# A change to a kernel

A Trainium2 kernel in Tile for eight cores. Each change is traced through the code before it is run; then its result is given, and at the end why.

## The inputs

From the reference program:

~~~python
D_MODEL = 1024
BATCH = 1
SEQ = 512
DEPTH = 1
D_RNN = 1024
RNN_BLOCKS = 4
RNN_BW = D_RNN // RNN_BLOCKS
CONV_W = 4
LRU_C = 8.0
ATT_GROUPS = ((128, 1), (512, 4), (2048, 16))
N_GROUPS = len(ATT_GROUPS)
ATT_HEADS = 8
ATT_HEAD_DIM = 64
ATT_W = ATT_HEADS * ATT_HEAD_DIM
ATT_BLOCK = 128
OFF_XR = 0
OFF_YR = OFF_XR + D_RNN
OFF_Q = OFF_YR + D_RNN
OFF_K = OFF_Q + N_GROUPS * ATT_W
OFF_V = OFF_K + N_GROUPS * ATT_W
OFF_GA = OFF_V + N_GROUPS * ATT_W
OFF_GB = OFF_GA + D_MODEL
N_IN = OFF_GB + D_MODEL
N_EXPERTS = 32
TOP_K = 4
D_FF = D_MODEL
SWIGLU_ALPHA = 1.702
SWIGLU_LIMIT = 7.0
MOE_BLOCK = 128
PLE_DIM = 256
ALPHA = (2.0 * DEPTH) ** 0.25
BETA = (8.0 * DEPTH) ** -0.25
LN_EPS = 1e-5
kernel_name = 'hybrid_rglru_dilated_attn_moe_deepnorm'
_first_inputs = setup_float32
_narrow_inputs = setup_float32
~~~

The reference program's inputs, by name, type and shape, before any split over the cores:

~~~text
x: bfloat16 [1, 512, 1024]
p: bfloat16 [1, 1, 512, 256]
w_in: bfloat16 [1, 1024, 8704]
conv_w: bfloat16 [1, 4, 1024]
conv_b: bfloat16 [1, 1024]
w_rg: bfloat16 [1, 4, 256, 256]
b_rg: bfloat16 [1, 1024]
w_ig: bfloat16 [1, 4, 256, 256]
b_ig: bfloat16 [1, 1024]
lru_lambda: bfloat16 [1, 1024]
w_rnn_out: bfloat16 [1, 1024, 1024]
w_att_out: bfloat16 [1, 512, 1024]
w_out: bfloat16 [1, 1024, 1024]
ln1_g: bfloat16 [1, 1024]
ln1_b: bfloat16 [1, 1024]
w_router: bfloat16 [1, 1024, 32]
b_router: bfloat16 [1, 32]
w_gate: bfloat16 [1, 32, 1024, 1024]
b_gate: bfloat16 [1, 32, 1024]
w_up: bfloat16 [1, 32, 1024, 1024]
b_up: bfloat16 [1, 32, 1024]
w_down: bfloat16 [1, 32, 1024, 1024]
b_down: bfloat16 [1, 32, 1024]
ln2_g: bfloat16 [1, 1024]
ln2_b: bfloat16 [1, 1024]
w_ple: bfloat16 [1, 256, 1024]
w_ple_gate: bfloat16 [1, 1024, 1024]
b_ple_gate: bfloat16 [1, 1024]
ln3_g: bfloat16 [1, 1024]
ln3_b: bfloat16 [1, 1024]
~~~

## The kernel

This version passes the check below.

~~~python
from contextlib import ExitStack
import numpy as np
import ml_dtypes
import concourse.bass as bass
from concourse import mybir
BF = mybir.dt.bfloat16
I32 = mybir.dt.int32
F32 = mybir.dt.float32
ACT = mybir.ActivationFunctionType
ALU = mybir.AluOpType
AX = mybir.AxisListType
ALPHA = 2.0 ** 0.25
EPS = 1e-5
GROUPS = [list(range(8))]
NEG = -1.0e30
OFF_YR, OFF_Q, OFF_K, OFF_V, OFF_GA, OFF_GB = 1024, 2048, 3584, 5120, 6656, 7680
WBUFS = 16
INFLIGHT = 4
NWARM = 10
CAP = 48
ALL = ("core_a", "core_b", "hbm")
def input_shard_spec():
    return {
        "p": (None, None, ALL, None),
        "conv_w": (None, None, ("core_a", "core_b")),
        "conv_b": (None, ("core_a", "core_b")),
        "w_rg": (None, ("core_a", "core_b"), None, "hbm"),
        "w_ig": (None, ("core_a", "core_b"), None, "hbm"),
        "b_rg": (None, ALL),
        "b_ig": (None, ALL),
        "lru_lambda": (None, ALL),
        "w_gate": (None, ALL, None, None),
        "w_up": (None, ALL, None, None),
        "w_down": (None, ALL, None, None),
        "b_gate": (None, ALL, None),
        "b_up": (None, ALL, None),
    }
def _constants():
    i = np.arange(128)
    cols = {}
    cols["ident"] = np.eye(128)
    cols["tri"] = (i[:, None] < i[None, :]).astype(np.float32)
    cols["ones"] = np.ones((128, 128))
    cols["iota"] = np.tile(i[None, :], (128, 1))
    sel = np.zeros((128, 4, 64))
    for b in range(4):
        for a in range(16):
            sel[a::16, b, b * 16 + a] = 1.0
    cols["sel"] = sel.reshape(128, 256)
    cols["pair"] = 0.5 * (i[:, None] % 64 == i[None, :] % 64)
    causal = i[:, None] >= i[None, :]
    cols["m2"] = np.where(causal & ((i[:, None] - i[None, :]) % 4 == 0), 0.0, NEG)
    return cols
def kernel(tc, ins, outs):
    nc = tc.nc
    pid = nc.partition_id()
    cols = _constants()
    offs, pos = {}, 0
    for k_, v_ in cols.items():
        offs[k_] = (pos, v_.shape[1])
        pos += v_.shape[1]
    table = nc.inline_tensor(np.concatenate(list(cols.values()), 1).astype(ml_dtypes.bfloat16))
    with ExitStack() as es:
        cp = es.enter_context(tc.tile_pool(name="cp", bufs=1))
        wp = es.enter_context(tc.tile_pool(name="wp", bufs=WBUFS))
        ex = es.enter_context(tc.tile_pool(name="ex", bufs=1))
        mix = tc.tile_pool(name="mix", bufs=1)
        mx = mix.__enter__()
        ps = tc.tile_pool(name="ps", bufs=4, space=bass.MemoryType.PSUM)
        pp = ps.__enter__()
        def c(name):
            o, n = offs[name]
            return consts[:, o:o + n]
        def f2k(name):
            return mx.tile([128, 512], F32, name=name, tag="f2k", bufs=6)
        def mmt():
            return pp.tile([128, 512], F32, name="mm")
        def tpt():
            return pp.tile([128, 1024], BF, name="tp", tag="mm")
        consts = cp.tile([128, pos], BF, name="consts")
        ident = consts[:, 0:128]
        xs = [mx.tile([128, 1024], BF, name=f"xs{r}", tag="f2k", bufs=6) for r in range(4)]
        x_v = ins["x"][0].rearrange("(i r) d -> i r d", r=4)
        w_in = ins["w_in"][0]
        def load_cols(dst, off, n, eng):
            eng.dma_start(out=dst, in_=w_in[:, bass.ds(off, n)].rearrange("(k p) c -> p k c", p=128))
        vrow = ex.tile([128, 128], BF, name="vrow")
        warm = mx.tile([128, 512], BF, name="warm", tag="f2k", bufs=6)
        nc.vector.memset(warm[:], 0.0)
        vrow2 = mx.tile([128, 128], BF, name="vrow2")
        nc.vector.memset(vrow2[:], 0.0)
        nc.vector.memset(vrow[:], 0.0)
        nc.scalar.dma_start(out=ident, in_=table[:, 0:128])
        for r in range(4):
            nc.sync.dma_start(out=xs[r][:], in_=x_v[:, r, :])
        nc.scalar.copy(warm[0:1, 0:1], warm[0:1, 1:2])
        nc.scalar.dma_start(out=vrow2[0:8, :], in_=ins["conv_w"][0].rearrange("k (h p) -> (k h) p", p=128))
        nc.scalar.dma_start(out=vrow2[8:10, :], in_=ins["conv_b"][:, :].rearrange("o (h p) -> (o h) p", p=128))
        nc.gpsimd.dma_start(out=vrow2[10:11, :], in_=ins["b_rg"][:, :])
        nc.gpsimd.dma_start(out=vrow2[11:12, :], in_=ins["b_ig"][:, :])
        nc.gpsimd.dma_start(out=vrow2[12:13, :], in_=ins["lru_lambda"][:, :])
        wxr = mx.tile([128, 8, 256], BF, name="wxr")
        wq01 = mx.tile([128, 8, 128], BF, name="wq01", tag="wz", bufs=3)
        wk01 = mx.tile([128, 8, 128], BF, name="wk01", tag="wz", bufs=3)
        wyr = mx.tile([128, 8, 128], BF, name="wyr", tag="wz", bufs=3)
        wqk2 = mx.tile([128, 8, 128], BF, name="wqk2")
        wv = mx.tile([128, 8, 192], BF, name="wv")
        wga = mx.tile([128, 8, 128], BF, name="wga")
        wgb = mx.tile([128, 8, 128], BF, name="wgb")
        wrg = mx.tile([128, 2, 128], BF, name="wrg")
        wig = mx.tile([128, 2, 128], BF, name="wig")
        load_cols(wxr, (pid // 2) * 256, 256, nc.sync)
        for g in range(2):
            load_cols(wq01[:, :, g * 64:(g + 1) * 64], OFF_Q + g * 512 + pid * 64, 64, nc.sync)
        for g in range(2):
            load_cols(wk01[:, :, g * 64:(g + 1) * 64], OFF_K + g * 512 + pid * 64, 64, nc.sync)
        load_cols(wqk2[:, :, 0:64], OFF_Q + 2 * 512 + pid * 64, 64, nc.sync)
        load_cols(wqk2[:, :, 64:128], OFF_K + 2 * 512 + pid * 64, 64, nc.sync)
        nc.sync.dma_start(out=consts[:, 128:], in_=table[:, 128:])
        nc.gpsimd.dma_start(out=wrg[:], in_=ins["w_rg"][0, 0].rearrange("(k p) c -> p k c", p=128))
        nc.gpsimd.dma_start(out=wig[:], in_=ins["w_ig"][0, 0].rearrange("(k p) c -> p k c", p=128))
        for g in range(3):
            load_cols(wv[:, :, g * 64:(g + 1) * 64], OFF_V + g * 512 + pid * 64, 64, nc.sync)
        load_cols(wga, OFF_GA + pid * 128, 128, nc.sync)
        load_cols(wyr, OFF_YR + pid * 128, 128, nc.sync)
        load_cols(wgb, OFF_GB + pid * 128, 128, nc.sync)
        nc.gpsimd.dma_start(out=vrow[0:32, :], in_=ins["b_gate"][0].rearrange("e (j p) -> (e j) p", p=128))
        nc.gpsimd.dma_start(out=vrow[32:64, :], in_=ins["b_up"][0].rearrange("e (j p) -> (e j) p", p=128))
        flight = []
        def piece(dst, src):
            d = nc.sync.dma_start(out=dst, in_=src)
            if len(flight) >= INFLIGHT:
                tc.add_manual_dep(d.ins, flight[-INFLIGHT].ins.name,
                                  mybir.DependencyInfo(mybir.DependencyClass.Sync, mybir.DependencyReason.DATA),
                                  reason="bulk loads in flight")
            flight.append(d)
        def half(src, q):
            w = wp.tile([128, 8, 512], BF, name="w")
            v = src[:, q * 512:(q + 1) * 512].rearrange("(k p) n -> p k n", p=128)
            for k in range(0, 8, 2):
                piece(w[:, k:k + 2, :], v[:, k:k + 2, :])
            return w
        def big(src):
            return [half(src, q) for q in range(2)]
        def cols_of(w, k, j):
            return w[j // 4][:, k, (j % 4) * 128:(j % 4 + 1) * 128]
        w_rnn = big(ins["w_rnn_out"][0])
        w_att = wp.tile([128, 4, 1024], BF, name="w")
        for b in range(4):
            piece(w_att[:, b, :], ins["w_att_out"][0].rearrange("(r b a) n -> b r a n", r=8, b=4)[b])
        w_out = big(ins["w_out"][0])
        xr = mx.tile([128, 2, 515], BF, name="xr")
        k0 = mx.tile([128, 512], BF, name="k0")
        k1 = mx.tile([128, 512], BF, name="k1")
        nc.vector.memset(xr[:, :, 0:3], 0.0)
        nc.vector.memset(k0[64:128, :], 0.0)
        nc.vector.memset(k1[0:64, :], 0.0)
        m0 = mx.tile([128, 4, 512], BF, name="m0")
        m1 = mx.tile([128, 128], BF, name="m1")
        nc.gpsimd.memset(m0[:], 0.0)
        nc.gpsimd.memset(m1[:], 0.0)
        fill = nc.gpsimd.to_reg(NEG)
        for r in range(4):
            mv_ = m0[:, r, :].rearrange("p (r j) -> p r j", r=4)
            nc.gpsimd.affine_select(mv_, mv_, [[-1, 4], [-4, 128]], ALU.is_ge, fill, base=r, channel_multiplier=4)
            nc.gpsimd.affine_select(mv_, mv_, [[1, 4], [4, 128]], ALU.is_ge, fill, base=128 - r, channel_multiplier=-4)
        nc.gpsimd.affine_select(m1[:], m1[:], [[-1, 128]], ALU.is_ge, fill, base=0, channel_multiplier=1)
        def own_tokens(dst, src, eng):
            for q in range(2):
                eng.dma_start(out=dst[q * 64:(q + 1) * 64, :], in_=src[:, q * 512:(q + 1) * 512])
        x_own = mx.tile([128, 512], BF, name="x_own")
        own_tokens(x_own, ins["x"][0, bass.ds(pid * 64, 64), :], nc.gpsimd)
        def vec_rows(pool, nm):
            tl = pool.tile([128, 512], BF, name=nm)
            own_tokens(tl, ins[nm][:, :].to_broadcast([64, 1024]), nc.gpsimd)
            return tl
        ln1 = (vec_rows(mx, "ln1_g"), vec_rows(mx, "ln1_b"))
        wr = ex.tile([128, 8, 32], BF, name="wr")
        nc.gpsimd.dma_start(out=wr[:], in_=ins["w_router"][0].rearrange("(k p) e -> p k e", p=128))
        br = ex.tile([1, 32], BF, name="br")
        nc.gpsimd.dma_start(out=br[:], in_=ins["b_router"][:, :])
        mhalf = ex.tile([128, 1], F32, name="mhalf")
        nc.vector.memset(mhalf[:], -0.5)
        quarter = mx.tile([128, 1], F32, name="quarter")
        nc.vector.memset(quarter[:], 0.25)
        ew = [[], [], [], []]
        def load_gate_up(e):
            g_, u_ = ins["w_gate"][0, e], ins["w_up"][0, e]
            g0, u0 = half(g_, 0), half(u_, 0)
            ew[e] += [[g0, half(g_, 1)], [u0, half(u_, 1)]]
        load_gate_up(0)
        load_gate_up(1)
        ew[0].append(big(ins["w_down"][0, 0]))
        vec = mx.tile([128, 13], F32, name="vec")
        sm = mx.tile([128, 8], F32, name="sm")
        diag = mx.tile([128, 8, 128], BF, name="diag")
        xT = mx.tile([128, 8, 512], BF, name="xT")
        xc = mx.tile([128, 2, 512], BF, name="xc")
        qA = mx.tile([128, 512], BF, name="qA")
        qC = mx.tile([64, 512], BF, name="qC")
        k2 = mx.tile([64, 512], BF, name="k2")
        vv = mx.tile([128, 4, 192], BF, name="vv")
        sg = mx.tile([128, 2, 512], BF, name="sg")
        hp = mx.tile([128, 512], BF, name="hp")
        oT = mx.tile([64, 512], BF, name="oT")
        oT_v = oT[:].rearrange("p (i r) -> p r i", r=4)
        def dil(tl, r):
            return tl.rearrange("p (i r) -> p r i", r=4)[:, r, :]
        def zmm(out, wt):
            for k in range(8):
                nc.tensor.matmul(out, lhsT=wt[:, k, :], rhs=xT[:, k, :], start=(k == 0), stop=(k == 7))
        front = tc.manual_schedule(engines={mybir.EngineType.PE, mybir.EngineType.Pool})
        front.__enter__()
        pw = mmt()
        for i in range(NWARM):
            nc.tensor.matmul(pw[:], lhsT=warm[:, 0:128], rhs=warm[:], start=True, stop=True)
        for r in range(4):
            tp = tpt()
            for k in range(8):
                nc.tensor.transpose(tp[:, k * 128:(k + 1) * 128], xs[r][:, k * 128:(k + 1) * 128], ident)
            for h, cp_ in ((0, nc.vector.tensor_copy), (1, nc.scalar.copy)):
                cp_(xT[:, h * 4:(h + 1) * 4, :].rearrange("p k (i r) -> p k r i", r=4)[:, :, r, :],
                    tp[:, h * 512:(h + 1) * 512].rearrange("p (k i) -> p k i", k=4))
        for h in range(2):
            pz = mmt()
            zmm(pz[:], wxr[:, :, h * 128:(h + 1) * 128])
            nc.scalar.copy(xr[:, h, 3:515], pz[:])
        pz = mmt()
        zmm(pz[:], wq01)
        nc.vector.tensor_copy(qA[:], pz[:])
        tp = tpt()
        nc.tensor.transpose(tp[:, 0:128], vrow2[:], ident)
        nc.vector.tensor_copy(vec[:], tp[:, 0:13])
        for q in range(8):
            nc.vector.tensor_scalar(diag[:, q, :], ident, vec[:, q:q + 1], None, ALU.mult)
        pz = mmt()
        zmm(pz[:], wk01)
        nc.vector.tensor_copy(k0[0:64, :], pz[0:64, :])
        nc.vector.tensor_copy(k1[64:128, :], pz[64:128, :])
        for h in range(2):
            pz = mmt()
            for k in range(4):
                nc.tensor.matmul(pz[:], lhsT=diag[:, 2 * k + h, :], rhs=xr[:, h, k:k + 512], start=(k == 0), stop=(k == 3))
            nc.scalar.activation(xc[:, h, :], pz[:], ACT.Identity, bias=vec[:, 8 + h:9 + h])
        lam = vec[:, 12:13]
        nc.scalar.activation(sm[:, 0:1], lam, ACT.Abs)
        nc.scalar.activation(sm[:, 1:2], sm[:, 0:1], ACT.Exp, scale=-1.0)
        nc.scalar.activation(sm[:, 2:3], sm[:, 1:2], ACT.Ln, bias=1.0)
        nc.vector.tensor_scalar(sm[:, 3:4], lam, -1.0, 0.0, ALU.mult, ALU.max)
        nc.vector.tensor_add(sm[:, 4:5], sm[:, 2:3], sm[:, 3:4])
        nc.vector.tensor_scalar(sm[:, 5:6], sm[:, 4:5], -4.0, None, ALU.mult)
        nc.vector.tensor_scalar(sm[:, 6:8], vec[:, 10:12], 0.5, None, ALU.mult)
        pz = mmt()
        zmm(pz[:], wqk2)
        nc.vector.tensor_copy(qC[:], pz[0:64, :])
        nc.vector.tensor_copy(k2[:], pz[64:128, :])
        sc = {}
        def scores(r):
            s = sc[r] = pp.tile([128, 1024], F32, name="s", bufs=2)
            nc.tensor.matmul(s[:, 0:512], lhsT=ident, rhs=m0[:, r, :], start=True, stop=False)
            nc.tensor.matmul(s[:, 0:512], lhsT=dil(qA[:], r), rhs=k0[:].rearrange("p (j r) -> p r j", r=4), start=False, stop=True)
            nc.tensor.matmul(s[:, 512:640], lhsT=ident, rhs=m1[:], start=True, stop=False)
            nc.tensor.matmul(s[:, 512:640], lhsT=dil(qA[:], r), rhs=dil(k1[:], r), start=False, stop=True)
            nc.tensor.matmul(s[:, 640:768], lhsT=ident, rhs=c("m2"), start=True, stop=False)
            nc.tensor.matmul(s[:, 640:768], lhsT=dil(qC[:], r), rhs=dil(k2[:], r), start=False, stop=True)
            st = mx.tile([128, 4], F32, name="st", bufs=2)
            nc.vector.tensor_reduce(st[:, 0:1], s[:, 0:768], AX.X, ALU.max)
            nc.vector.tensor_scalar(st[:, 1:2], st[:, 0:1], -0.125, None, ALU.mult)
            pe = mx.tile([128, 768], BF, name="pe", tag="wz", bufs=3)
            nc.scalar.activation(pe[:], s[:, 0:768], ACT.Exp, bias=st[:, 1:2], scale=0.125, accum_out=st[:, 2:3])
            nc.vector.reciprocal(st[:, 3:4], st[:, 2:3])
            nc.vector.tensor_scalar(pe[:], pe[:], st[:, 3:4], None, ALU.mult)
            sc[r] = pe
        def probs_T(r):
            tp = tpt()
            for j in range(6):
                nc.tensor.transpose(tp[:, j * 128:(j + 1) * 128], sc[r][:, j * 128:(j + 1) * 128], ident)
            pt = mx.tile([128, 768], BF, name="pt", tag="wz", bufs=3)
            nc.scalar.copy(pt[:], tp[:, 0:768])
            sc[r] = pt
        def attend(r):
            po = mmt()
            for j in range(6):
                lv = vv[:, j, 0:64] if j < 4 else vv[:, r, (j - 3) * 64:(j - 2) * 64]
                nc.tensor.matmul(po[0:64, 0:128], lhsT=lv, rhs=sc[r][:, j * 128:(j + 1) * 128], start=(j == 0), stop=(j == 5))
            nc.vector.tensor_copy(oT_v[:, r, :], po[0:64, 0:128])
        def merge_gate(i, w):
            pz = mmt()
            zmm(pz[:], w)
            nc.scalar.activation(sg[:, i, :], pz[:], ACT.Tanh, scale=0.5)
            nc.vector.tensor_scalar(sg[:, i, :], sg[:, i, :], 0.5, 0.5, ALU.mult, ALU.add)
        def heat(t, n):
            for i in range(n):
                nc.tensor.matmul(t[:, 0:512], lhsT=ident, rhs=consts[:, 0:512], start=True, stop=True)
        scores(0)
        th = []
        for i, w in enumerate((wrg, wig)):
            pz = mmt()
            for h in range(2):
                nc.tensor.matmul(pz[:], lhsT=w[:, h, :], rhs=xc[:, h, :], start=(h == 0), stop=(h == 1))
            t_ = f2k(f"th{i}")
            nc.scalar.activation(t_[:], pz[:], ACT.Tanh, bias=sm[:, 6 + i:7 + i], scale=0.5)
            th.append(t_)
        a_t, bx = th
        nc.scalar.activation(a_t[:], a_t[:], ACT.Exp, bias=sm[:, 5:6], scale=sm[:, 5:6])
        a2 = f2k("a2")
        nc.vector.tensor_mul(a2[:], a_t[:], a_t[:])
        nc.scalar.activation(a2[:], a2[:], ACT.Sqrt, bias=quarter[:], scale=-0.25)
        scores(1)
        for h in range(2):
            pz = mmt()
            for r2 in range(2):
                for k in range(8):
                    nc.tensor.matmul(pz[:, r2 * 192:(r2 + 1) * 192], lhsT=dil(xT[:, k, :], 2 * h + r2), rhs=wv[:, k, :],
                                     start=(k == 0), stop=(k == 7))
            nc.scalar.copy(vv[:, 2 * h:2 * h + 2, :].rearrange("p r d -> p (r d)"), pz[:, 0:384])
        nc.vector.scalar_tensor_tensor(bx[:], bx[:], 1.0, xc[:, bass.ds(pid % 2, 1), :].rearrange("p o t -> p (o t)"),
                                       ALU.add, ALU.mult)
        probs_T(0)
        merge_gate(0, wga)
        scores(2)
        attend(0)
        probs_T(1)
        nc.vector.tensor_mul(bx[:], bx[:], a2[:])
        hh = f2k("hh")
        nc.vector.tensor_tensor_scan(hh[:], a_t[:], bx[:], 0.0, ALU.mult, ALU.add)
        pz = mmt()
        zmm(pz[:], wyr)
        yr = f2k("yr")
        y2 = f2k("y2")
        G0 = 0.7978845608028654
        nc.scalar.copy(yr[:], pz[:])
        nc.scalar.activation(y2[:], pz[:], ACT.Square)
        scores(3)
        attend(1)
        probs_T(2)
        nc.vector.tensor_scalar(y2[:], y2[:], 0.044715 * G0, G0, ALU.mult, ALU.add)
        nc.vector.tensor_mul(y2[:], y2[:], yr[:])
        nc.scalar.activation(y2[:], y2[:], ACT.Tanh)
        nc.vector.scalar_tensor_tensor(y2[:], y2[:], 1.0, yr[:], ALU.add, ALU.mult)
        nc.vector.scalar_tensor_tensor(hp[:], y2[:], 0.5, hh[:], ALU.mult, ALU.mult)
        merge_gate(1, wgb)
        attend(2)
        probs_T(3)
        ht = pp.tile([128, 1024], F32, name="s", bufs=2)
        heat(ht, 3)
        attend(3)
        g_all = mx.tile([128, 2, 8, 64], BF, name="g_all")
        h_all = mx.tile([128, 8, 64], BF, name="h_all")
        o_all = mx.tile([128, 4, 64], BF, name="o_all")
        with tc.collective(replica_groups=GROUPS, shared_outs=[g_all[:], h_all[:], o_all[:]], sems=4) as cc:
            a2a = "R p (S t) -> S p R t"
            i2 = cc.remote_dma_broadcast_einops(h_all[:], hp[:], remote_sem=cc.sems[2], rearrange=a2a)
            i0 = cc.remote_dma_broadcast_einops(g_all[:, 0], sg[:, 0, :], remote_sem=cc.sems[0], rearrange=a2a)
            i1 = cc.remote_dma_broadcast_einops(g_all[:, 1], sg[:, 1, :], remote_sem=cc.sems[1], rearrange=a2a)
            i3 = cc.remote_dma_broadcast_einops(o_all[:], oT[:], remote_sem=cc.sems[3],
                                                rearrange="R (b a) (S t) -> S (R a) b t", sizes={"a": 16})
            cc.wait_inc(cc.sems[0], i0, acquire=[g_all[:, 0]])
            cc.wait_inc(cc.sems[1], i1, acquire=[g_all[:, 1]])
            cc.wait_inc(cc.sems[2], i2, acquire=[h_all[:]])
            cc.wait_inc(cc.sems[3], i3, acquire=[o_all[:]])
        ya = mmt()
        for j in range(8):
            for k in range(8):
                nc.tensor.matmul(ya[:, j * 64:(j + 1) * 64], lhsT=cols_of(w_rnn, k, j), rhs=h_all[:, k, :],
                                 start=(k == 0), stop=(k == 7))
        t1 = f2k("t1")
        t2 = f2k("t2")
        nc.vector.tensor_mul(t1[:], ya[:], g_all[:, 0].rearrange("p r t -> p (r t)"))
        heat(ht, 10)
        yb = mmt()
        for j in range(8):
            for k in range(4):
                nc.tensor.matmul(yb[:, j * 64:(j + 1) * 64], lhsT=w_att[:, k, j * 128:(j + 1) * 128], rhs=o_all[:, k, :],
                                 start=(k == 0), stop=(k == 3))
        heat(ht, 5)
        mg = mx.tile([128, 8, 64], BF, name="mg")
        for h in range(2):
            hs = slice(h * 256, (h + 1) * 256)
            nc.vector.tensor_mul(t2[:, hs], yb[:, hs], g_all[:, 1].rearrange("p r t -> p (r t)")[:, hs])
            nc.vector.tensor_add(mg[:].rearrange("p r t -> p (r t)")[:, hs], t1[:, hs], t2[:, hs])
        pair = ex.tile([128, 128], F32, name="pair")
        nc.vector.tensor_copy(pair[:], c("pair"))
        def by_halves(out, lhs_of, w, n=8, first=True):
            for k in range(n):
                for q in range(2):
                    nc.tensor.matmul(out[q * 64:(q + 1) * 64, :], lhsT=lhs_of(k), rhs=w(k, q),
                                     start=(first and k == 0), stop=(k == n - 1))
        def layer_norm(pool, pq, res, gb, outs_):
            bs = ex.tile([128, 6], F32, name="bs", bufs=2)
            nc.vector.bn_stats(bs[:], res[:])
            mv = ex.tile([128, 8], F32, name="mv", bufs=2)
            nc.vector.bn_aggr(mv[:, 0:2], bs[:])
            nc.vector.tensor_scalar(mv[:, 1:2], mv[:, 1:2], EPS, None, ALU.add)
            nc.tensor.matmul(pq[:, 0:2], lhsT=pair[:], rhs=mv[:, 0:2], start=True, stop=True)
            nc.vector.tensor_copy(mv[:, 2:4], pq[:, 0:2])
            nc.vector.tensor_sub(mv[:, 4:5], mv[:, 0:1], mv[:, 2:3])
            nc.vector.scalar_tensor_tensor(mv[:, 5:6], mv[:, 4:5], mv[:, 4:5], mv[:, 3:4], ALU.mult, ALU.add)
            nc.gpsimd.tensor_tensor(mv[:, 6:7], mv[:, 5:6], mhalf[:], ALU.pow)
            nc.vector.scalar_tensor_tensor(res[:], res[:], mv[:, 2:3], gb[0][:], ALU.subtract, ALU.mult)
            for o in outs_:
                nc.vector.scalar_tensor_tensor(o[:], res[:], mv[:, 6:7], gb[1][:], ALU.mult, ALU.add)
        r1 = ex.tile([128, 512], F32, name="res", bufs=2)
        ph = mmt()
        by_halves(ph, lambda k: mg[:, k, :], lambda k, q: w_out[q][:, k, :])
        nc.vector.scalar_tensor_tensor(r1[:], x_own[:], ALPHA, ph[:], ALU.mult, ALU.add)
        x1 = ex.tile([128, 512], F32, name="x1")
        x1h = ex.tile([128, 512], BF, name="x1h")
        layer_norm(pp, mmt(), r1, ln1, [x1h, x1])
        ps.__exit__(None, None, None)
        mix.__exit__(None, None, None)
        mo = es.enter_context(tc.tile_pool(name="mo", bufs=1, reuse_waits="tile"))
        ps2 = tc.tile_pool(name="ps2", bufs=4, space=bass.MemoryType.PSUM, reuse_waits="tile")
        pp = ps2.__enter__()
        banks = [pp.tile([128, 512], F32, name=f"mm{i}", tag=f"mm{i}", bufs=1) for i in range(4)]
        turn = [0]
        def mm2():
            turn[0] += 1
            return banks[turn[0] % 4]
        def tp2():
            return pp.tile([128, 1024], BF, name="tp", bufs=2)
        for z in banks:
            nc.scalar.mul(z[:], consts[:, 0:512], 0.0)
        x_all = mo.tile([128, 8, 512], BF, name="x_all", tag="land")
        x1l = mo.tile([128, 512], BF, name="x1l")
        nc.vector.tensor_sub(x1l[:], x1[:], x1h[:])
        G = mo.tile([64, 32], BF, name="G")
        G_all = mo.tile([128, 4, 32], BF, name="G_all")
        ccx = tc.collective(replica_groups=GROUPS, shared_outs=[x_all[:], G_all[:]], sems=2)
        cc = ccx.__enter__()
        ix = cc.remote_dma_broadcast_einops(x_all[:], x1h[:], remote_sem=cc.sems[0],
                                            repeat="R (c a) f -> S (R a) c f", sizes={"a": 16})
        xhT = mo.tile([128, 2, 512], BF, name="xhT")
        for i, xx in enumerate((x1h, x1l)):
            tp = tp2()
            for j in range(4):
                nc.tensor.transpose(tp[:, j * 128:(j + 1) * 128], xx[:, j * 128:(j + 1) * 128], ident)
            (nc.vector.tensor_copy if i else nc.scalar.copy)(xhT[:, i, :], tp[:, 0:512])
        pl = mm2()
        nc.tensor.matmul(pl[0:64, 0:32], lhsT=c("ones")[0:1, 0:64], rhs=br[:], start=True, stop=False)
        for i in range(2):
            for j in range(4):
                for q in range(2):
                    nc.tensor.matmul(pl[0:64, 0:32], lhsT=xhT[:, i, j * 128 + q * 64:j * 128 + (q + 1) * 64],
                                     rhs=wr[:, q * 4 + j, :], start=False, stop=(i == 1 and j == 3 and q == 1))
        lg = mo.tile([64, 32], F32, name="lg")
        nc.vector.tensor_copy(lg[:], pl[0:64, 0:32])
        top = mo.tile([64, 8], F32, name="top")
        nc.vector.max(top[:], lg[:])
        msk = mo.tile([64, 32], F32, name="msk")
        nc.vector.tensor_scalar(msk[:], lg[:], top[:, 3:4], None, ALU.is_ge)
        rs = mo.tile([64, 4], F32, name="rs")
        nc.vector.tensor_scalar(rs[:, 0:1], top[:, 0:1], -1.0, None, ALU.mult)
        nc.scalar.activation(lg[:], lg[:], ACT.Exp, bias=rs[:, 0:1])
        nc.vector.tensor_mul(lg[:], lg[:], msk[:])
        nc.vector.tensor_reduce(rs[:, 1:2], lg[:], AX.X, ALU.add)
        nc.vector.reciprocal(rs[:, 2:3], rs[:, 1:2])
        g_made = nc.vector.tensor_scalar(G[:], lg[:], rs[:, 2:3], None, ALU.mult)
        ig = cc.remote_dma_broadcast_einops(G_all[:], G[:], remote_sem=cc.sems[1],
                                            repeat="R (b a) f -> S (R a) b f", sizes={"a": 16})
        at = len(flight)
        load_gate_up(2)
        tc.add_manual_dep(flight[at].ins, g_made.ins.name,
                          mybir.DependencyInfo(mybir.DependencyClass.Sync, mybir.DependencyReason.DATA),
                          reason="gates first")
        ew[1].append(big(ins["w_down"][0, 1]))
        load_gate_up(3)
        ew[2].append(big(ins["w_down"][0, 2]))
        ew[3].append(big(ins["w_down"][0, 3]))
        wple = wp.tile([128, 2, 1024], BF, name="w")
        piece(wple[:], ins["w_ple"][0].rearrange("(k p) n -> p k n", p=128))
        wpg = big(ins["w_ple_gate"][0])
        ln2 = (vec_rows(mo, "ln2_g"), vec_rows(mo, "ln2_b"))
        ln3 = (vec_rows(mo, "ln3_g"), vec_rows(mo, "ln3_b"))
        bd = mo.tile([32, 1024], BF, name="bd")
        nc.gpsimd.dma_start(out=bd[:], in_=ins["b_down"][0])
        bpg = mo.tile([1, 1024], BF, name="bpg")
        nc.gpsimd.dma_start(out=bpg[:], in_=ins["b_ple_gate"][:, :])
        p_own = mo.tile([64, 256], BF, name="p_own")
        nc.gpsimd.dma_start(out=p_own[:], in_=ins["p"][0, 0])
        cc.wait_inc(cc.sems[0], ix, acquire=[x_all[:]])
        cc.wait_inc(cc.sems[1], ig, acquire=[G_all[:]])
        ccx.__exit__(None, None, None)
        GT = mo.tile([32, 64], BF, name="GT")
        tp = tp2()
        nc.tensor.transpose(tp[0:32, 0:64], G[:], ident[0:64, 0:64])
        nc.vector.tensor_copy(GT[:], tp[0:32, 0:64])
        ht = pp.tile([128, 512], F32, name="py", bufs=2)
        heat(ht, 9)
        Gl = mo.tile([128, 4, 4], F32, name="Gl")
        nc.vector.tensor_copy(Gl[:], G_all[:, :, bass.ds(pid * 4, 4)])
        mk = mo.tile([128, 4, 4], BF, name="mk")
        nc.vector.tensor_scalar(mk[:], Gl[:], 0.0, None, ALU.is_gt)
        pc = mm2()
        for b in range(4):
            for b2 in range(b):
                nc.tensor.matmul(pc[:, b * 4:(b + 1) * 4], lhsT=c("ones"), rhs=mk[:, b2, :], start=(b2 == 0), stop=False)
            nc.tensor.matmul(pc[:, b * 4:(b + 1) * 4], lhsT=c("tri"), rhs=mk[:, b, :], start=(b == 0), stop=True)
        for b in range(4):
            nc.tensor.matmul(pc[:, 16:20], lhsT=c("ones"), rhs=mk[:, b, :], start=(b == 0), stop=(b == 3))
        tg = mo.tile([128, 4, 4], F32, name="tg")
        nc.vector.scalar_tensor_tensor(tg[:].rearrange("p b e -> p (b e)"), pc[:, 0:16], 1.0,
                                       mk[:].rearrange("p b e -> p (b e)"), ALU.add, ALU.mult)
        nc.vector.tensor_scalar(tg[:], tg[:], -1.0, None, ALU.add)
        cnt = mo.tile([1, 4], I32, name="cnt")
        nc.vector.tensor_scalar(cnt[:], pc[0:1, 16:20], 1.0, float(CAP), ALU.max, ALU.min)
        full = mo.tile([1, 6], I32, name="full")
        nc.vector.tensor_copy(full[:, 0:4], pc[0:1, 16:20])
        nc.vector.tensor_reduce(full[:, 4:5], pc[0:1, 16:20], AX.X, ALU.max)
        iota = c("iota")
        tgo = mo.tile([128, 4], F32, name="tgo")
        Gh = mo.tile([128, 4, 4], F32, name="Gh")
        nc.vector.tensor_scalar(Gh[:], Gl[:], 0.5, None, ALU.mult)
        def dyn_mm(e, out, lhsT, rhs, start, stop, wide=0):
            srs, move = width[e]
            m = nc.tensor.matmul(out.shape_from_register(srs[0]), lhsT=lhsT, rhs=rhs.shape_from_register(srs[wide]),
                                 start=start, stop=stop)
            tc.add_manual_dep(m.ins, move.ins.name,
                              mybir.DependencyInfo(mybir.DependencyClass.NoSync, mybir.DependencyReason.SCHED_ONLY),
                              reason="shape register")
        def static_mm(e, out, lhsT, rhs, start, stop):
            nc.tensor.matmul(out, lhsT=lhsT, rhs=rhs, start=start, stop=stop)
        def slots(e):
            s0 = mo.tile([128, 4, 128], BF, name="Sel", bufs=2)
            s1 = mo.tile([128, 4, 128], BF, name="SelG", bufs=2)
            if CAP < 128:
                nc.vector.memset(s0[:], 0.0)
                nc.vector.memset(s1[:], 0.0)
            for b in range(4):
                nc.vector.tensor_scalar(s0[:, b, 0:CAP], iota[:, 0:CAP], tg[:, b, e:e + 1], None, ALU.is_equal)
            for b in range(4):
                nc.vector.tensor_scalar(s1[:, b, 0:CAP], iota[:, 0:CAP], tg[:, b, e:e + 1], Gh[:, b, e:e + 1], ALU.is_equal, ALU.mult)
            return s0, s1
        def gather(e, s0, mm_):
            xg = mo.tile([128, 8, 128], BF, name="xg", bufs=2)
            for q in range(2):
                pg = mm2()
                for k4 in range(4):
                    for b in range(4):
                        mm_(e, pg[:, k4 * 128:(k4 + 1) * 128], x_all[:, q * 4 + b, k4 * 128:(k4 + 1) * 128], s0[:, b, :],
                            b == 0, b == 3)
                (nc.vector.tensor_copy if q else nc.scalar.copy)(xg[:, q * 4:(q + 1) * 4, :].rearrange("p k s -> p (k s)"), pg[:])
            return xg
        def swiglu(pg, pu, hT, q):
            gb = mo.tile([128, 512], BF, name="gb", bufs=2)
            ub = mo.tile([128, 512], BF, name="ub", bufs=2)
            tt = mo.tile([128, 512], BF, name="tt", bufs=2)
            nc.vector.tensor_scalar(gb[:], pg[:], 7.0, None, ALU.min)
            nc.scalar.activation(tt[:], gb[:], ACT.Tanh, scale=0.851)
            nc.vector.tensor_scalar(ub[:], pu[:], -7.0, 7.0, ALU.max, ALU.min)
            nc.vector.scalar_tensor_tensor(tt[:], tt[:], 1.0, gb[:], ALU.add, ALU.mult)
            nc.vector.scalar_tensor_tensor(hT[:, q * 4:(q + 1) * 4, :].rearrange("p j s -> p (j s)"), ub[:], 1.0, tt[:],
                                           ALU.add, ALU.mult)
        def gate_up(e, xg):
            hT = mo.tile([128, 8, 128], BF, name="hT", bufs=2)
            for q in range(2):
                pg, pu = mm2(), mm2()
                for (pt_, w, vo) in ((pg, ew[e][0][q], 0), (pu, ew[e][1][q], 32)):
                    for j4 in range(4):
                        j = q * 4 + j4
                        js = slice(j4 * 128, (j4 + 1) * 128)
                        for k in range(8):
                            dyn_mm(e, pt_[:, js], w[:, k, js], xg[:, k, :], k == 0, False)
                        r = vo + e * 8 + j
                        dyn_mm(e, pt_[:, js], vrow[:], ident[:, r:r + 1].to_broadcast([128, 128]), False, True, wide=1)
                swiglu(pg, pu, hT, q)
            return hT
        def down(e, hT):
            ys = mo.tile([128, 1024], BF, name="ys", bufs=3)
            for q in range(2):
                down_half(ew[e][2], hT, ys, q)
            return ys
        def down_half(wd, hT, ys, q):
            py = pp.tile([128, 512], F32, name="py", bufs=2)
            for j in range(8):
                nc.tensor.matmul(py[:], lhsT=hT[:, j, :], rhs=wd[q][:, j, :], start=(j == 0), stop=(j == 7))
            (nc.vector.tensor_copy if q else nc.scalar.copy)(ys[:, q * 512:(q + 1) * 512], py[:])
        def gates_T(s1):
            g = mo.tile([128, 4, 128], BF, name="GTe", bufs=4)
            tp = tp2()
            for b in range(4):
                nc.tensor.transpose(tp[:, b * 128:(b + 1) * 128], s1[:, b, :], ident)
            nc.vector.tensor_copy(g[:].rearrange("p b t -> p (b t)"), tp[:, 0:512])
            return g
        part = mo.tile([128, 4, 1024], BF, name="part")
        s0, s1 = slots(0)
        xg = gather(0, s0, static_mm)
        width = []
        for e in range(4):
            n = nc.tensor.value_load(cnt[0:1, e:e + 1], min_val=1, max_val=CAP)
            srs = [nc.tensor.shape_register(2 * e + i) for i in range(2)]
            width.append((srs, nc.tensor.move_shape(srs, [[(1, n)], [(0, n)]])))
        fullest = nc.values_load(full[0:1, 4:5], min_val=0, max_val=512)
        ys, GTe, hT = [], [], []
        def overflow(e, blk):
            f_hT, f_ys, f_gt = hT[2], ys[1], GTe[0]
            wg, wu, wd = ew[3][0], ew[3][1], ew[2][2]
            nc.vector.tensor_scalar(tgo[:], tg[:, :, e], float(-CAP * blk), None, ALU.add)
            for b in range(4):
                nc.vector.tensor_scalar(s0[:, b, 0:CAP], iota[:, 0:CAP], tgo[:, b:b + 1], None, ALU.is_equal)
                nc.vector.tensor_scalar(s1[:, b, 0:CAP], iota[:, 0:CAP], tgo[:, b:b + 1], Gh[:, b, e:e + 1], ALU.is_equal, ALU.mult)
            for q in range(2):
                pg = mm2()
                for k4 in range(4):
                    for b in range(4):
                        nc.tensor.matmul(pg[:, k4 * 128:(k4 + 1) * 128], lhsT=x_all[:, q * 4 + b, k4 * 128:(k4 + 1) * 128],
                                         rhs=s0[:, b, :], start=(b == 0), stop=(b == 3))
                nc.scalar.copy(xg[:, q * 4:(q + 1) * 4, :].rearrange("p k s -> p (k s)"), pg[:])
            for q in range(2):
                pg, pu = mm2(), mm2()
                for pt_, w, vo in ((pg, wg[q], 0), (pu, wu[q], 32)):
                    for j4 in range(4):
                        js = slice(j4 * 128, (j4 + 1) * 128)
                        r = vo + e * 8 + q * 4 + j4
                        for k in range(8):
                            nc.tensor.matmul(pt_[:, js], lhsT=w[:, k, js], rhs=xg[:, k, :], start=(k == 0), stop=False)
                        nc.tensor.matmul(pt_[:, js], lhsT=vrow[:], rhs=ident[:, r:r + 1].to_broadcast([128, 128]),
                                         start=False, stop=True)
                swiglu(pg, pu, f_hT, q)
            for b in range(4):
                tp = tp2()
                nc.tensor.transpose(tp[:, 0:128], s1[:, b, :], ident)
                nc.vector.tensor_copy(f_gt[:, b, :], tp[:, 0:128])
            for q in range(2):
                down_half(wd, f_hT, f_ys, q)
                for b in range(4):
                    po = mm2()
                    nc.tensor.matmul(po[:], lhsT=f_gt[:, b, :], rhs=f_ys[:, q * 512:(q + 1) * 512], start=True, stop=True)
                    sl = slice(q * 512, (q + 1) * 512)
                    nc.vector.tensor_add(part[:, b, sl], po[:], part[:, b, sl])
        def overflow_all():
            counts = [nc.values_load(full[0:1, e:e + 1], min_val=0, max_val=512) for e in range(4)]
            for e in range(4):
                with tc.If(counts[e] > CAP):
                    for w, src in ((ew[3][0], "w_gate"), (ew[3][1], "w_up"), (ew[2][2], "w_down")):
                        for q in range(2):
                            v = ins[src][0, e][:, q * 512:(q + 1) * 512].rearrange("(k p) n -> p k n", p=128)
                            nc.sync.dma_start(out=w[q][:], in_=v)
                    overflow(e, 1)
                    for blk in range(2, -(-512 // CAP)):
                        with tc.If(counts[e] > CAP * blk):
                            overflow(e, blk)
        def combine_first():
            for q in range(2):
                for b in range(4):
                    po = mm2()
                    for i in range(3):
                        nc.tensor.matmul(po[:], lhsT=GTe[i][:, b, :], rhs=ys[i][:, q * 512:(q + 1) * 512],
                                         start=(i == 0), stop=(i == 2))
                    (nc.vector.tensor_copy if b % 2 else nc.scalar.copy)(part[:, b, q * 512:(q + 1) * 512], po[:])
        for e in range(4):
            hT.append(gate_up(e, xg))
            GTe.append(gates_T(s1))
            if e < 3:
                s0, s1 = slots(e + 1)
                xg = gather(e + 1, s0, dyn_mm)
            if e > 0:
                ys.append(down(e - 1, hT[e - 1]))
        pT = mo.tile([128, 2, 64], BF, name="pT")
        tp = tp2()
        for k in range(2):
            nc.tensor.transpose(tp[:, k * 64:(k + 1) * 64], p_own[:, k * 128:(k + 1) * 128], ident[0:64, 0:64])
        nc.vector.tensor_copy(pT[:].rearrange("p k t -> p (k t)"), tp[:, 0:128])
        y3 = mo.tile([128, 1024], BF, name="ys", bufs=3)
        down_half(ew[3][2], hT[3], y3, 0)
        combine_first()
        with tc.If(fullest > CAP):
            overflow_all()
        p_all = mo.tile([128, 4, 1024], BF, name="p_all", tag="land")
        with tc.collective(replica_groups=GROUPS, shared_outs=[p_all[:]], sems=2) as cc:
            incs = []
            for q in range(2):
                sl = slice(q * 512, (q + 1) * 512)
                if q:
                    down_half(ew[3][2], hT[3], y3, 1)
                for b in range(4):
                    po = mm2()
                    nc.tensor.matmul(po[:], lhsT=GTe[3][:, b, :], rhs=y3[:, sl], start=True, stop=(b % 2 == 1))
                    if b % 2:
                        nc.vector.tensor_add(part[:, b, sl], po[:], part[:, b, sl])
                    else:
                        nc.tensor.matmul(po[:], lhsT=ident, rhs=part[:, b, sl], start=False, stop=True)
                        nc.scalar.copy(part[:, b, sl], po[:])
                incs.append(cc.remote_dma_broadcast_einops(p_all[:, :, sl], part[:, :, sl], remote_sem=cc.sems[q],
                                                           rearrange="R (S a) b f -> S (R a) b f"))
            for q in range(2):
                cc.wait_inc(cc.sems[q], incs[q], acquire=[p_all[:, :, q * 512:(q + 1) * 512]])
        ple = mo.tile([128, 512], F32, name="ple")
        pq = mm2()
        by_halves(pq, lambda k: pT[:, k, :], lambda k, q: wple[:, k, q * 512:(q + 1) * 512], n=2)
        nc.vector.tensor_scalar(ple[:], pq[:], 0.5, None, ALU.mult)
        r2 = ex.tile([128, 512], F32, name="res", bufs=2)
        ph = mm2()
        for q in range(2):
            nc.tensor.matmul(ph[q * 64:(q + 1) * 64, :], lhsT=GT[:], rhs=bd[:, q * 512:(q + 1) * 512], start=True, stop=False)
        for q in range(2):
            for b in range(4):
                nc.tensor.matmul(ph[q * 64:(q + 1) * 64, :], lhsT=c("sel")[:, b * 64:(b + 1) * 64],
                                 rhs=p_all[:, b, q * 512:(q + 1) * 512], start=False, stop=(b == 3))
        nc.vector.scalar_tensor_tensor(r2[:], x1[:], ALPHA, ph[:], ALU.mult, ALU.add)
        x2 = mo.tile([128, 512], F32, name="x2")
        x2h = mo.tile([128, 512], BF, name="x2h")
        layer_norm(pp, mm2(), r2, ln2, [x2h, x2])
        x2T = mo.tile([128, 4, 128], BF, name="x2T")
        tp = tp2()
        for j in range(4):
            nc.tensor.transpose(tp[:, j * 128:(j + 1) * 128], x2h[:, j * 128:(j + 1) * 128], ident)
        nc.vector.tensor_copy(x2T[:].rearrange("p k t -> p (k t)"), tp[:, 0:512])
        r3 = ex.tile([128, 512], F32, name="res", bufs=2)
        ph = mm2()
        for q in range(2):
            nc.tensor.matmul(ph[q * 64:(q + 1) * 64, :], lhsT=c("ones")[0:1, 0:64], rhs=bpg[:, q * 512:(q + 1) * 512],
                             start=True, stop=False)
        by_halves(ph, lambda k: x2T[:, k % 4, (k // 4) * 64:(k // 4 + 1) * 64], lambda k, q: wpg[q][:, k, :], first=False)
        tt = mo.tile([128, 512], F32, name="tg3")
        nc.scalar.activation(tt[:], ph[:], ACT.Tanh, scale=0.5)
        nc.vector.scalar_tensor_tensor(tt[:], tt[:], 1.0, ple[:], ALU.add, ALU.mult)
        nc.vector.scalar_tensor_tensor(r3[:], x2[:], ALPHA, tt[:], ALU.mult, ALU.add)
        xo = mo.tile([128, 512], BF, name="xo")
        layer_norm(pp, mm2(), r3, ln3, [xo])
        every = mo.tile([128, 8, 512], BF, name="every", tag="land")
        with tc.collective(replica_groups=GROUPS, shared_outs=[every[:]], sems=1) as cc:
            inc = cc.remote_dma_broadcast_einops(every[:], xo[:], remote_sem=cc.sems[0],
                                                 repeat="R (c a) f -> S (R a) c f", sizes={"a": 16})
            cc.wait_inc(cc.sems[0], inc, acquire=[every[:]])
        o_v = outs[0][0].rearrange("(r b a) d -> b r a d", r=8, b=4)
        for b in range(4):
            for q in range(2):
                (nc.sync if b % 2 else nc.scalar).dma_start(out=o_v[b][:, :, q * 512:(q + 1) * 512], in_=every[:, q * 4 + b, :])
        front.__exit__(None, None, None)
        ps2.__exit__(None, None, None)
~~~

## The check

Each version is built for the chip and then run in the instruction-level simulator with its race detector on. The run must end, and the outputs must be finite and agree with the reference within bounds. A version can fail by a data race, a semaphore race, a deadlock, NaN or inf, wrong values, a read of memory that it has not written, or a refusal by the build. The simulator fills memory that was never written with NaN and refuses most reads of bytes that still belong to an earlier tile. Tile gives a tile its slot at its first write; tiles of one tag take their slots in the order in which the code first writes them, while other ready work may be reordered; a deadlock over slots is found when the kernel is built. The race detector takes semaphore waits and drains, with what follows from them, as order. Queue order serves between TensorE's matmuls and transposes, except in the row-tile case below; on another engine it does not order a compute instruction's write after an earlier compute instruction's read, whatever the distance. It also counts as data races, when nothing orders them, two engines on one PSUM bank and 32-partition quadrant, reads included; two matmuls from different row tiles of one tiling mode into one bank and quadrant; and two Pool instructions in which different Q7 cores both read or both write the same 16 partitions, the cores being counted from each operand's start partition. A wait on an engine's compute instruction covers its earlier compute instructions. Most reads of SBUF or PSUM bytes last written under another tensor's name are refused, padding included.

## Change 1, to the kernel above

~~~diff
--- before.py
+++ after.py
@@ -506,7 +506,6 @@
         nc.vector.tensor_scalar(cnt[:], pc[0:1, 16:20], 1.0, float(CAP), ALU.max, ALU.min)
         full = mo.tile([1, 6], I32, name="full")
         nc.vector.tensor_copy(full[:, 0:4], pc[0:1, 16:20])
-        nc.vector.tensor_reduce(full[:, 4:5], pc[0:1, 16:20], AX.X, ALU.max)
         iota = c("iota")
         tgo = mo.tile([128, 4], F32, name="tgo")
         Gh = mo.tile([128, 4, 4], F32, name="Gh")
@@ -590,10 +589,16 @@
             n = nc.tensor.value_load(cnt[0:1, e:e + 1], min_val=1, max_val=CAP)
             srs = [nc.tensor.shape_register(2 * e + i) for i in range(2)]
             width.append((srs, nc.tensor.move_shape(srs, [[(1, n)], [(0, n)]])))
+        mka = mo.tile([128, 4, 32], BF, name="mka")
+        nc.vector.tensor_scalar(mka[:], G_all[:], 0.0, None, ALU.is_gt)
+        pa = mm2()
+        for b in range(4):
+            nc.tensor.matmul(pa[:, 0:32], lhsT=c("ones"), rhs=mka[:, b, :], start=(b == 0), stop=(b == 3))
+        nc.vector.tensor_reduce(full[:, 4:5], pa[0:1, 0:32], AX.X, ALU.max)
         fullest = nc.values_load(full[0:1, 4:5], min_val=0, max_val=512)
         ys, GTe, hT = [], [], []
-        def overflow(e, blk):
-            f_hT, f_ys, f_gt = hT[2], ys[1], GTe[0]
+        def overflow(e, blk, ov):
+            f_hT, f_ys, f_gt = hT[3], y3, GTe[0]
             wg, wu, wd = ew[3][0], ew[3][1], ew[2][2]
             nc.vector.tensor_scalar(tgo[:], tg[:, :, e], float(-CAP * blk), None, ALU.add)
             for b in range(4):
@@ -627,19 +632,30 @@
                     po = mm2()
                     nc.tensor.matmul(po[:], lhsT=f_gt[:, b, :], rhs=f_ys[:, q * 512:(q + 1) * 512], start=True, stop=True)
                     sl = slice(q * 512, (q + 1) * 512)
-                    nc.vector.tensor_add(part[:, b, sl], po[:], part[:, b, sl])
+                    nc.vector.tensor_add(ov[:, b, sl], po[:], ov[:, b, sl])
         def overflow_all():
             counts = [nc.values_load(full[0:1, e:e + 1], min_val=0, max_val=512) for e in range(4)]
+            ov, got = (t[:].rearrange("p k n -> p (k n)").rearrange("p (b n) -> p b n", b=4) for t in ew[3][2])
+            nc.vector.memset(ov, 0.0)
             for e in range(4):
                 with tc.If(counts[e] > CAP):
                     for w, src in ((ew[3][0], "w_gate"), (ew[3][1], "w_up"), (ew[2][2], "w_down")):
                         for q in range(2):
                             v = ins[src][0, e][:, q * 512:(q + 1) * 512].rearrange("(k p) n -> p k n", p=128)
                             nc.sync.dma_start(out=w[q][:], in_=v)
-                    overflow(e, 1)
+                    overflow(e, 1, ov)
                     for blk in range(2, -(-512 // CAP)):
                         with tc.If(counts[e] > CAP * blk):
-                            overflow(e, blk)
+                            overflow(e, blk, ov)
+            with tc.collective(replica_groups=GROUPS, shared_outs=[got], sems=1) as cc:
+                inc = cc.remote_dma_broadcast_einops(got, ov, remote_sem=cc.sems[0], rearrange="R (S a) b f -> S (R a) b f")
+                cc.wait_inc(cc.sems[0], inc, acquire=[got])
+            po = mm2()
+            for q in range(2):
+                for b in range(4):
+                    nc.tensor.matmul(po[q * 64:(q + 1) * 64, :], lhsT=c("sel")[:, b * 64:(b + 1) * 64],
+                                     rhs=got[:, b, q * 512:(q + 1) * 512], start=(b == 0), stop=(b == 3))
+            nc.vector.scalar_tensor_tensor(x1[:], po[:], 1.0 / ALPHA, x1[:], ALU.mult, ALU.add)
         def combine_first():
             for q in range(2):
                 for b in range(4):
@@ -661,12 +677,14 @@
         for k in range(2):
             nc.tensor.transpose(tp[:, k * 64:(k + 1) * 64], p_own[:, k * 128:(k + 1) * 128], ident[0:64, 0:64])
         nc.vector.tensor_copy(pT[:].rearrange("p k t -> p (k t)"), tp[:, 0:128])
+        front.__exit__(None, None, None)
+        front = tc.manual_schedule(engines={mybir.EngineType.PE, mybir.EngineType.Pool, mybir.EngineType.Activation,
+                                            mybir.EngineType.DVE})
+        front.__enter__()
         y3 = mo.tile([128, 1024], BF, name="ys", bufs=3)
         down_half(ew[3][2], hT[3], y3, 0)
         combine_first()
-        with tc.If(fullest > CAP):
-            overflow_all()
-        p_all = mo.tile([128, 4, 1024], BF, name="p_all", tag="land")
+        p_all = wp.tile([128, 4, 1024], BF, name="w")
         with tc.collective(replica_groups=GROUPS, shared_outs=[p_all[:]], sems=2) as cc:
             incs = []
             for q in range(2):
@@ -689,6 +707,8 @@
         pq = mm2()
         by_halves(pq, lambda k: pT[:, k, :], lambda k, q: wple[:, k, q * 512:(q + 1) * 512], n=2)
         nc.vector.tensor_scalar(ple[:], pq[:], 0.5, None, ALU.mult)
+        with tc.If(fullest > CAP):
+            overflow_all()
         r2 = ex.tile([128, 512], F32, name="res", bufs=2)
         ph = mm2()
         for q in range(2):
~~~

### Trace

1. The hunks, in order.
 - Hunk 1 drops the `tensor_reduce` into `full[:, 4:5]` from `pc[0:1, 16:20]`.
 - Hunk 2 adds `mka`, one more `mm2()` turn (`pa`), and writes `full[:, 4:5]` from 32 counts. `overflow` takes `ov` and uses `hT[3]` and `y3` as scratch.
 - Hunk 3 lets `overflow_all` view the two tiles of `ew[3][2]` as `ov` and `got`, zero `ov`, run a collective with one semaphore, and add the result to `x1`.
 - Hunk 4 closes the first `front` and opens a manual schedule that also holds Activation and DVE. It takes the `If` out of its place before the exchange and moves `p_all` from tag "land" to `wp` tag "w".
 - Hunk 5 puts the `If` after `ple`.

2. `full[:, 4:5]`: who writes it before `values_load(full[0:1, 4:5], ...)`? The new `tensor_reduce` is on the line just above, on VectorE, with one PSUM operand. `full[:, 0:4]` is still written by its `tensor_copy`. `mka` is written whole from `G_all`, which `cc.wait_inc(cc.sems[1], ig, acquire=[G_all[:]])` covers. `pa[:, 0:32]` is four matmuls, b = 0 with start and b = 3 with stop, so each row holds the counts of 32 experts, at most 512 and exact in fp32. Every core holds the same `G_all`, so `fullest` is equal on all eight, and a collective inside the `If` is entered by all or by none. This closes.

3. The extra turn of `mm2()` for `pa` moves each later tile up to the `If` to the next of four banks. Do dynamic widths then meet unwritten columns? All four banks are zeroed whole by `nc.scalar.mul(z[:], consts[:, 0:512], 0.0)`, so stale columns are finite whichever bank is used, and `s1` gates them with zeros. This closes.

4. `p_all` under tag "w": [128, 4, 1024] bf16 is 8 KiB per partition, equal to `[128, 8, 512]`. Tiles of the tag in order: `w_rnn` 2, `w_att` 1, `w_out` 2, two gate/up loads 8, `w_down` 0 two (15), gate/up 2 four (19), down 1 two (21), gate/up 3 four (25), down 2 two (27), down 3 two (29), `wple` (30), `wpg` two (32), `p_all` 33. Still needed at `p_all` are tiles 22 to 32, eleven of 16 slots. Tiles 16 to 21 are last read by `gate_up(2, ...)` and `down(1, ...)`, both earlier on TensorE. A slot is available.

5. `ov` and `got`: `ew[3][2]` is last read as weights by `down_half(ew[3][2], hT[3], y3, 1)`, before the new place of the `If`. `ov` is zeroed whole before any add. `got` is acquired by `wait_inc` before the `sel` matmuls. `x1` gains `po / ALPHA`, and `r2` then multiplies by `ALPHA`, so the contribution enters once. `y3` and `hT[3]` are likewise finished by then: the last `GTe[3]`/`y3` matmuls are in the exchange block. The arithmetic closes.

6. The manual schedule. TensorE and Pool were already kept in code order; from the new `front.__enter__()` Activation and DVE are too. The next lines on Activation are the copy in `down_half(..., y3, 0)` and then the copies of `combine_first()`. Does this order agree with the slots?
 `y3 = mo.tile([128, 1024], BF, name="ys", bufs=3)` is the fourth tile of tag "ys". The loop appended three: `down(0)` at e = 1, `down(1)` at e = 2, `down(2)` at e = 3. All three are read in `combine_first` by `rhs=ys[i][:, q * 512:(q + 1) * 512]` for i = 0, 1, 2, with q = 0 and 1, b = 0 to 3. So no "ys" slot is free until a matmul of the final group (q = 1, b = 3) has read its tile.

7. The first write of `y3` is `(nc.vector.tensor_copy if q else nc.scalar.copy)(ys[:, q * 512:(q + 1) * 512], py[:])` with q = 0, which is `nc.scalar.copy` on Activation. It therefore waits for the release of `ys[0]`: eight groups of `combine_first` matmuls must be done.
 Those groups, by hand, with banks named from the first group: group 0 (q0 b0) bank A, evacuated by Activation; group 1 (q0 b1) bank B, DVE; group 2 (q0 b2) bank C, Activation; group 3 (q0 b3) bank D, DVE; group 4 (q1 b0) bank A again.
 Group 4 must wait until bank A has been copied to `part[:, 0, 0:512]` by `nc.scalar.copy`. That copy stands behind the `y3` copy in the fixed Activation order. ScalarE is strict FIFO, as the Trainium skill's PSUM page states of its queue, so the later copy cannot pass once the order is set.

8. The cycle: `y3` copy waits for the release of `ys[0]`; the release waits for group 7; group 7 follows group 4 on TensorE; group 4 waits for the Activation copy of group 0; that copy waits behind the `y3` copy. Could another bank break it? There are four `banks` and `combine_first` uses eight turns, so no. Could `py` break it? `py` has two slots and only feeds the copy. Could `y3` take a different slot? `ys[1]` and `ys[2]` are read by the same last group.
 In the earlier version Activation was outside the manual schedule, so the group 0 and group 2 copies could be placed ahead of the `y3` copy while it waited for its slot. The new engine list removes exactly that freedom.

9. The remaining DVE order: copies of groups 1 and 3 come first on DVE after `pT`, so DVE adds no second cycle here. The exchange loop is reached only after step 8's instructions.

10. Weighing: the counts, the collective under a uniform condition, `p_all` and the reuse of `ew[3][2]` all close. The slot cycle does not depend on data or timing, since every link is fixed by code order. It should be met when the schedule is built, before any value is computed. The forecast is a deadlock over the "ys" slots.

Verdict before the run: it deadlocks (chance of passing: 7 in 100).

### Result

The version deadlocked.

~~~text
concourse.bass_interp.DeadlockException: Deadlock detected!
Tile ys_2038 (needed by I-2048, InstTensorCopy from kernel.py::576) is waiting for a slot of tag 'ys' (without tag= or offset=, a tile's tag is its name) of pool 'mo' (bufs=3); all of that tag's slots are held by ys_1584, ys_1820, ys_2009.
If the tiles on a line above must be live at the same time, raise bufs= for their tag or give some of them another tag.
Core 0, ins I-2052, InstTensorCopy from kernel.py::666 deadlocked waiting for instruction I-2048, InstTensorCopy from kernel.py::576 to start in instruction I-2052
Core 0, ins I-2060, InstTensorCopy from kernel.py::666 deadlocked waiting for instruction I-2052, InstTensorCopy from kernel.py::666 to start in instruction I-2060
Core 0, ins I-2065, InstMatmult from kernel.py::664 deadlocked waiting for instruction I-2052, InstTensorCopy from kernel.py::666 to complete in instruction I-2065
Core 0, ins I-2066, InstMatmult from kernel.py::664 deadlocked waiting for instruction I-2065, InstMatmult from kernel.py::664 to start in instruction I-2066
Core 0, ins I-2067, InstMatmult from kernel.py::664 deadlocked waiting for instruction I-2066, InstMatmult from kernel.py::664 to start in instruction I-2067
Core 0, ins I-2068, InstTensorCopy from kernel.py::666 deadlocked waiting for instruction I-2067, InstMatmult from kernel.py::664 to complete in instruction I-2068
Core 0, ins I-2068, InstTensorCopy from kernel.py::666 deadlocked waiting for instruction I-2060, InstTensorCopy from kernel.py::666 to start in instruction I-2068
Core 0, ins I-2071, InstMatmult from kernel.py::664 deadlocked waiting for instruction I-2070, Ins
~~~

## Trying a fix

Steps 7 and 8 found it: I-2048 is the `y3` copy waiting for a "ys" slot, I-2052 and I-2060 the `combine_first` copies queued behind it, I-2065 group 4's first matmul. The repair must put the first write of `y3` after `combine_first()`.

~~~diff
--- before.py
+++ after.py
@@ -683,6 +683,6 @@
         front.__enter__()
         y3 = mo.tile([128, 1024], BF, name="ys", bufs=3)
+        combine_first()
         down_half(ew[3][2], hT[3], y3, 0)
-        combine_first()
         p_all = wp.tile([128, 4, 1024], BF, name="w")
         with tc.collective(replica_groups=GROUPS, shared_outs=[p_all[:]], sems=2) as cc:
~~~

All eight groups now read the three held "ys" tiles and are copied out before the `y3` copy comes up on Activation, so its slot is free by then. No tile or space is added, and `y3` is still written before the exchange reads it. The remaining risk is a fault hidden so far: the collective inside the `If`, its views `ov` and `got`, or `p_all` in its new pool. That costs some confidence. Chance of passing: 77 in 100.

The patched version passed the check.

The run confirms that the swap cures the cycle; the patched version was not run on a chip. The forecast's "copied out before the `y3` copy" is too wide: only the even-b copies precede it on Activation. VectorE makes the other four, and the slot needs only the matmuls' reads. Given up: TensorE no longer issues the first half of `y3` before `combine_first`. The "must" before the patch is too strong: leaving Activation outside the schedule also removes the cycle, as would a tag of its own for `y3`.

## Why change 1 failed

The rule that decides the case comes from the check and the message: a tile takes its slot at its first write, and under a fixed engine order nothing later on that engine can pass a write that waits for its slot. In the kernel before change 1 Activation stood outside the schedule, so its copies could go ahead of the `y3` copy.

On a chip. The build stops while the instructions are being ordered, so no program exists and nothing reaches a chip.

The trace in hindsight. The forecast was right, and by the real cause: steps 6 to 8 found it. Recounted: `p_all` is tile 33 of tag "w" (2 + 1 + 2 + 8 + 2 + 4 + 2 + 4 + 2 + 2 + 1 + 2 = 32 before it), and the tiles still needed, 22 to 32, are eleven of 16. The result bears out step 7, which says that the later Activation copies cannot pass the `y3` copy. The closings of steps 2 to 5 are borne out only by the patched version, which keeps those lines. Whether the `If` arm runs with the test's data is not shown; if it does not, the pass says nothing of the values that step 5 computes for it.

To carry over. When a change puts one more engine under a fixed schedule, list the first write of each tile on that engine and check that the releases its slot waits for need nothing later in that engine's order.
